# A change to a kernel

A Trainium2 kernel in Tile for eight cores. Each change is traced through the code before it is run; then its result is given, and at the end why.

## The inputs

From the reference program:

~~~python
D_MODEL = 2048
BATCH = 1
SEQ = 256
DEPTH = 1
GRID_W = 64
CTX_LEN = 256
EPS = 1e-6
N_MOD = 6
DN_HEADS = 8
DN_DK = 128
DN_DV = 128
DN_CONV = 5
DN_CHUNK = 64
MLA_HEADS = 8
MLA_Q_RANK = 512
MLA_KV_RANK = 256
MLA_NOPE = 128
MLA_ROPE = 64
MLA_V = 128
MLA_SCALE = (MLA_NOPE + MLA_ROPE) ** -0.5
Q_BLOCK = 128
ROPE_BASE = 10000.0
FN_GROUPS = 4
FN_GROUP_W = 256
N_BRANCH = 3
BRANCH_W = DN_HEADS * DN_DV
FF_HIDDEN = ((8 * D_MODEL + 3 * 256 - 1) // (3 * 256)) * 256
DN_QKV_W = DN_HEADS * (2 * DN_DK + DN_DV)
DN_Z_W = DN_HEADS * DN_DV
FN_W = FN_GROUPS * FN_GROUP_W
IN_SPLITS = (DN_QKV_W, DN_Z_W, 2 * DN_HEADS, 2 * DN_HEADS, MLA_Q_RANK, MLA_KV_RANK, MLA_ROPE, FN_W, N_BRANCH * D_MODEL)
N_IN = sum(IN_SPLITS)
kernel_name = "hybrid_dit_deltanet_fnet_mla"
_drawn_inputs = setup_float32
def setup_float32(seed: int = 0) -> dict:
    key = jax.random.key(0)
    ks = jax.random.split(key, 20)
    f32 = jnp.float32
    nrm = lambda k, shape, scale: jax.random.normal(k, shape, f32) * scale
    dt = jnp.exp(jax.random.uniform(ks[10], (DEPTH, 2, DN_HEADS), f32, minval=math.log(1e-3), maxval=math.log(1e-1)))
    return {
        "x": nrm(ks[0], (BATCH, SEQ, D_MODEL), 1.0),
        "c": nrm(ks[1], (BATCH, D_MODEL), 1.0),
        "ctx": nrm(ks[2], (BATCH, CTX_LEN, D_MODEL), 1.0),
        "c_ctx": nrm(ks[3], (D_MODEL,), 1.0),
        "w_ada": nrm(ks[4], (DEPTH, D_MODEL, N_MOD * D_MODEL), 0.5 * D_MODEL ** -0.5),
        "b_ada": nrm(ks[5], (DEPTH, N_MOD * D_MODEL), 0.02),
        "norm_g": 1.0 + nrm(ks[6], (DEPTH, 4, D_MODEL), 0.05),
        "w_in": nrm(ks[7], (DEPTH, D_MODEL, N_IN), D_MODEL ** -0.5),
        "dn_conv": nrm(ks[8], (DEPTH, DN_CONV, DN_QKV_W), DN_CONV ** -0.5),
        "dn_a_log": jnp.log(jax.random.uniform(ks[9], (DEPTH, 2, DN_HEADS), f32, minval=1.0, maxval=16.0)),
        "dn_dt_bias": dt + jnp.log(-jnp.expm1(-dt)),
        "dn_norm_g": 1.0 + nrm(ks[11], (DEPTH, DN_DV), 0.05),
        "mla_q_norm_g": 1.0 + nrm(ks[12], (DEPTH, MLA_Q_RANK), 0.05),
        "mla_kv_norm_g": 1.0 + nrm(ks[13], (DEPTH, MLA_KV_RANK), 0.05),
        "w_uq": nrm(ks[14], (DEPTH, MLA_Q_RANK, MLA_HEADS * (MLA_NOPE + MLA_ROPE)), MLA_Q_RANK ** -0.5),
        "w_ukv": nrm(ks[15], (DEPTH, MLA_KV_RANK, MLA_HEADS * (MLA_NOPE + MLA_V)), MLA_KV_RANK ** -0.5),
        "w_branch": nrm(ks[16], (DEPTH, N_BRANCH, BRANCH_W, D_MODEL), BRANCH_W ** -0.5),
        "w_out": nrm(ks[17], (DEPTH, D_MODEL, D_MODEL), D_MODEL ** -0.5),
        "w_ffn_in": nrm(ks[18], (DEPTH, D_MODEL, 2 * FF_HIDDEN), D_MODEL ** -0.5),
        "w_ffn_out": nrm(ks[19], (DEPTH, FF_HIDDEN, D_MODEL), FF_HIDDEN ** -0.5),
    }
def setup_float32(seed=0):
    import zlib
    import numpy as np
    out = dict(_drawn_inputs(seed))
    spreads = {}
    factors = {'dn_norm_g': 5.722, 'mla_q_norm_g': 8.0, 'mla_kv_norm_g': 8.0}
    for name, (base, spread) in spreads.items():
        noise = np.random.default_rng([zlib.crc32(name.encode()), seed]).standard_normal(out[name].shape)
        drawn = base * np.exp(spread * noise) if base else spread * noise
        out[name] = __import__('jax').numpy.asarray(drawn.astype(out[name].dtype))
    for name, factor in factors.items():
        out[name] = (out[name] * factor).astype(out[name].dtype)
    return out
def setup_inputs():
    return {k: jnp.asarray(v).astype(jnp.bfloat16) for k, v in setup_float32(0).items()}
~~~

## The kernel

This version passes the check below. Parts that the changes do not touch are left out, as marked.

~~~python
import math
import ml_dtypes
import numpy as np
import concourse.bass as bass
from concourse import mybir
BF = mybir.dt.bfloat16
F32 = mybir.dt.float32
AF = mybir.ActivationFunctionType
ALU = mybir.AluOpType
GRP = [list(range(8))]
EPS = 1e-6
NEG = -30000.0
MS = 108
def input_shard_spec():
    return {}
def _consts():
    i = np.arange(128)
    J, I = i[:, None], i[None, :]
    ident = np.eye(128)
    ones = np.ones((128, 128))
    tri = [(J <= I) * 1.0, (J >= I) * 1.0]
# ... lines 22 to 26 left out
        same = (J // (2 * s)) == (I // (2 * s))
# ... lines 28 to 34 left out
    krs = np.zeros((128, 128))
    for k in range(64):
        krs[44 + k, k] = 1.0
        blk, off = k // 16, k % 16
        if blk in (0, 2):
# ... lines 40 to 42 left out
    dup = np.zeros((128, 128))
# ... lines 44 to 52 left out
    cs = np.zeros((128, 512))
# ... lines 54 to 57 left out
    C, S = np.cos(w) / 16.0, np.sin(w) / 16.0
    dl = np.concatenate([C, S], 1).reshape(2, 128, 512).transpose(1, 0, 2).reshape(128, 1024)
    mq = np.zeros((128, 8))
    mkv = np.zeros((128, 8))
# ... lines 62 to 87 left out
def kernel(tc, ins, outs):
# ... lines 89 to 94 left out
    NEARLY = 256
    pid = nc.sync.partition_id()
    pida = nc.scalar.partition_id()
    V, A, T, G = nc.vector, nc.scalar, nc.tensor, nc.gpsimd
# ... lines 99 to 105 stand in the diff
            return pp.tile(shape, dt, name=name, tag="m", bufs=2)
        def psF(shape, dt=F32, name="pf"):
            return pp.tile(shape, dt, name=name, tag="f", bufs=2)
        def st(shape, dt=BF, name="t", tag=None, bufs=1):
            return sb.tile(shape, dt, name=name, tag=tag or name, bufs=bufs)
        OVB, OVC, OVD, OVE = 52608, 68992, 93568, 109952
        def ov(shape, name, off, dt=BF):
            return wp.tile(shape, dt, name=name, offset=off)
# ... lines 114 to 117 left out
        wuq = ov([MS, 6, 256], "wuq", 142720)
        wkv = st([MS, 3, 256], name="wkv")
        gqk = st([MS, 9], name="gqk")
# ... lines 121 to 123 left out
        xsl = [ov([128, 2, 4, 128], f"xsl{l}", 122240 + 2048 * l) for l in range(6)]
# ... lines 125 to 130 left out
        def cst(n, a=0, b=None):
            o, w = off[n]
            return const[:, o + a:o + (w if b is None else b)]
        xc = st([128, 4, 256], name="xc")
        A.dma_start(out=cstg[0:16, :], in_=ins["c"][0].rearrange("(k f) -> k f", f=128))
        A.dma_start(out=cstg[16:32, :], in_=ins["c_ctx"].rearrange("(k f) -> k f", f=128))
        A.dma_start(out=const[:, 0:NEARLY], in_=c_dram[:, 0:NEARLY])
# ... lines 138 to 146 left out
        A.dma_start(out=stage[123:124, :], in_=ins["dn_norm_g"][:, :])
# ... lines 148 to 154 left out
        def gate(dst, src):
            G.tensor_copy(dst, src)
# ... lines 157 to 169 left out
        lsc = st([128, 1], F32, name="lsc")
# ... lines 171 to 175 left out
        one = st([128, 1], F32, name="one")
        V.memset(one[:], 1.0)
        ident, ones = cst("ident"), cst("ones")
        def rsqrt(out, in_, n, tmp, bias=None):
            A.activation(tmp, in_, AF.Ln, bias=epst[0:tmp.shape[0], :], scale=1.0 / n)
            A.activation(out, tmp, AF.Exp, bias=zero[0:tmp.shape[0], :] if bias is None else bias[0:tmp.shape[0], :], scale=-0.5)
        def sigm(out, in_, tmp):
            A.activation(tmp, in_, AF.Exp, scale=-1.0)
            A.activation(tmp, tmp, AF.Ln, bias=one[0:tmp.shape[0], :])
            A.activation(out, tmp, AF.Exp, scale=-1.0)
        def allgather(dst, src, pat="R p f -> S p R f"):
            with tc.collective(replica_groups=GRP, shared_outs=[dst], sems=1) as cc:
                n = cc.remote_dma_broadcast_einops(dst, src, remote_sem=cc.sems[0], repeat=pat)
                cc.wait_inc(cc.sems[0], n, acquire=[dst])
        cnt = [0]
        def evac(out, in_):
            cnt[0] += 1
            if cnt[0] % 2:
                A.copy(out, in_)
            else:
                V.tensor_copy(out, in_)
# ... lines 197 to 204 left out
        misc = ov([MS, 8, 512], "misc", OVE)
# ... lines 206 to 223 left out
        KO = [2 * r + t for t in range(2) for r in range(8)]
        def hT(k, a, b):
            return hTt[k % 2][:, k // 2, a:b]
        def proj(ps, w, a=0, b=512):
            for n, k in enumerate(KO):
                T.matmul(ps, lhsT=w[:, k, :], rhs=hT(k, a, b), start=n == 0, stop=n == 15)
        misc_s = st([MS, 512], name="misc_s")
        with tc.collective(replica_groups=GRP, shared_outs=[ssa[:], hTt[0][:], hTt[1][:], misc[:]], sems=4) as cc:
            ccx = [cc]
            def bcast(i, dst, src, cc=None):
                cc = cc or ccx[0]
                n = cc.remote_dma_broadcast_einops(dst, src, remote_sem=cc.sems[i], repeat="R p f -> S p R f")
                cc.wait_inc(cc.sems[i], n, acquire=[dst])
# ... lines 237 to 270 left out
            w_v = wload("w_v", pid * 128 + 2048, 128, 11648)
# ... lines 272 to 285 left out
        ukv = ins["w_ukv"][0]
        uqc, ukc = bass.ds(pid * 192, 192), bass.ds(pid * 256, 256)
        gq, gkv = ins["mla_q_norm_g"][0], ins["mla_kv_norm_g"][0]
        col = lambda v: v.rearrange("(p o) -> p o", o=1)
# ... lines 290 to 303 stand in the diff
        nc.sync.dma_start(out=wuq[:, 1:5, 0:192], in_=uq[76:508, uqc].rearrange("(r p) c -> p r c", p=MS))
        nc.sync.dma_start(out=wuq[0:4, 5, 0:192], in_=uq[508:512, uqc])
        nc.sync.dma_start(out=wkv[4:108, 0, :], in_=ukv[0:104, ukc])
        nc.sync.dma_start(out=wkv[:, 1, :], in_=ukv[104:212, ukc])
        nc.sync.dma_start(out=wkv[0:44, 2, :], in_=ukv[212:256, ukc])
        dwt = st([128, 2, 2, 128], name="dwt")
        nc.sync.dma_start(out=dwt[:], in_=dw_dram[bass.ds((pid % 2) * 128, 128), :].rearrange("p (a b c) -> p a b c", a=2, b=2))
        ada25 = []
        def ada_load(s):
            t_ = ov([128, 16, 256], f"ada{s + 2}", OVB + 8192 * (s % 2))
            nc.sync.dma_start(out=t_[:, 0:8, :], in_=ada_src(s + 2, 0, 8))
            nc.sync.dma_start(out=t_[:, 8:16, :], in_=ada_src(s + 2, 8, 16))
            ada25.append(t_)
        ada_load(0)
        ada_load(1)
        w_g = [wload(f"w_g{b}", pid * 256 + 5984 + b * 2048, 256, 28032 + 8192 * b, ksplit=2) for b in range(3)]
        def m2(s0, m2p):
            for s in (s0, s0 + 1):
                for t in range(2):
                    for k in range(16):
                        T.matmul(m2p[:, s - s0, t:t + 1], lhsT=ada25[s][:, k, t * 128:(t + 1) * 128], rhs=scv[:, k, 0:1], start=k == 0, stop=k == 15)
            V.tensor_tensor(m2s[:, s0:s0 + 2, :], m2p[:], bv[:, 2 + s0:4 + s0, :], op=ALU.add)
        m2s = st([128, 4, 2], F32, name="m2s")
        act = {}
        nrm = {}
        qps_, accs, sgs, nrms = {1: kp}, {}, {}, {}
        def qkv_mm(j, w):
# ... lines 331 to 337 stand in the diff
            for tap in ts:
                sft = tap - 2
                lo, hi = max(0, -sft), 256 - max(0, sft)
# ... lines 341 to 347 stand in the diff
            V.tensor_tensor(act[j][:], accs[j][:].rearrange("p a t -> p (a t)"), sgs[j][:], op=ALU.mult)
        def l2a(j):
            sq = st([128, 512], name="sq", tag="sq", bufs=2)
# ... lines 351 to 357 stand in the diff
            V.tensor_tensor(nrm[j][:], act[j][:], nrms[j][:], op=ALU.mult)
        def totok(src, dst):
            tp = psD([128, 4, 128], BF, name="tp2")
            for c in range(4):
                T.transpose(tp[:, c, :], src[:, c * 128:(c + 1) * 128], ident)
# ... lines 363 to 369 stand in the diff
        taps(1, 1, 3, 0, 4)
        sig(1)
        bps = psD([128, 4, 4], name="bps")
        for c in range(4):
# ... lines 374 to 386 left out
        A.activation(ea[:], alog[:], AF.Exp)
        gbf = st([128, 4, 2], name="gbf")
        V.scalar_tensor_tensor(gbf[:], in0=sp8[:, :, 2:4], scalar=-1.0, in1=ea[:].unsqueeze(1).to_broadcast([128, 4, 2]), op0=ALU.mult, op1=ALU.mult)
        lnb = st([128, 4, 2], name="lnb")
# ... lines 391 to 396 stand in the diff
        T.matmul(gps[:, 1, :, :].rearrange("p c d -> p (c d)"), lhsT=ones, rhs=gbf[:].rearrange("p c d -> p (c d)"), start=True, stop=True)
        ngc = st([128, 4, 2], F32, name="ngc")
        V.tensor_scalar(ngc[:], gps[:, 0], -1.0, None, op0=ALU.mult)
        egc = st([128, 4, 2], F32, name="egc")
        A.activation(egc[:], gps[:, 0], AF.Exp)
        bege = st([128, 4, 2], F32, name="bege")
        V.tensor_tensor(bege[:], egc[:], beta[:], op=ALU.mult)
        kdec = st([128, 4, 2], F32, name="kdec")
        V.tensor_tensor(kdec[:], gps[:, 1], ngc[:], op=ALU.add)
        A.activation(kdec[:], kdec[:], AF.Exp)
        egl = st([128, 4, 2], F32, name="egl")
# ... lines 408 to 422 stand in the diff
            msk = cst("ms", d * 128, d * 128 + 128)
            for c in range(4):
                T.matmul(rb[:, c, :], lhsT=gbf[:, c, d:d + 1].to_broadcast([128, 128]), rhs=tri, start=True, stop=False)
                T.matmul(rb[:, c, :], lhsT=lnb[:, c, d:d + 1].to_broadcast([128, 128]), rhs=ident, start=False, stop=False)
                T.matmul(rb[:, c, :], lhsT=ident, rhs=msk, start=False, stop=True)
# ... lines 428 to 436 stand in the diff
        taps(2, 0, 4)
        sig(2)
        l2b(0)
# ... lines 440 to 447 stand in the diff
        V.tensor_tensor(b0[:], AT[:], lvm0.unsqueeze(2).to_broadcast([128, 2, 4, 128]), op=ALU.mult)
        TT = ov([128, 2, 4, 128], "TT", OVC + 12288)
        idb = ident.unsqueeze(1).unsqueeze(1).to_broadcast([128, 2, 4, 128])
        V.tensor_tensor(TT[:], idb, b0[:], op=ALU.subtract)
        Tm = ov([128, 2, 4, 128], "Tm", OVC + 14336)
        for d in range(2):
            tp = psD([128, 4, 128], BF, name="tp3")
# ... lines 455 to 524 stand in the diff
        V.memset(zb[:], 0.0)
        T.matmul(opt[:].rearrange("p c t -> p (c t)"), lhsT=ident, rhs=zb[:], start=True, stop=False)
        S = [None, None]
# ... lines 528 to 533 stand in the diff
                T.matmul(vp[:], lhsT=TT[:, d, c, :], rhs=Vb[:, c, d, :], start=True, stop=step == 0)
                if step:
                    T.matmul(vp[:], lhsT=nwT[:, d, c, :], rhs=S[d][:], start=False, stop=True)
                vn = st([128, 128], name="vn", tag="vn", bufs=4)
                if d:
# ... lines 539 to 575 stand in the diff
        orr = ov([128, 256], "orr", OVC + 18432 + 1024, F32)
        rsqrt(orr[:], op_[:], 128, orl[:])
        rz = ov([128, 256], "rz", OVC + 18432 + 2048, F32)
        V.tensor_tensor(rz[:], orr[:], zs[:], op=ALU.mult)
# ... lines 580 to 717 stand in the diff
        h2a = [ov([128, 8, 256], f"h2a{ct}", OVB + 8192 + 4096 * ct) for ct in range(2)]
        cc5 = tc.collective(replica_groups=GRP, shared_outs=[m_a[0][:], m_a[1][:], sta[:], h2a[0][:], h2a[1][:]], sems=5)
        ccx[0] = cc5.__enter__()
        acc2 = [None, None]
        for b in (1, 2, 0):
            for ct in range(2):
                Pb = psF([128, 256], name="Pb")
                for r in range(8):
                    src = ydn_a[:, r, :] if b == 0 else yfm_a[:, r, (b - 1) * 256:b * 256]
# ... lines 727 to 736 left out
        m2(2, psF([128, 2, 2], name="m2q"))
# ... lines 738 to 757 left out
        for tt in range(2):
            xo = xc[:, 2 + tt, :]
            xa_ = st([128, 256], F32, name="xa", tag="xa", bufs=2)
            V.tensor_tensor(xa_[:], xo, a3r, op=ALU.mult)
            xa.append(xa_)
# ... lines 763 to 768 stand in the diff
                for r in range(8):
                    T.matmul(Y[tt][:], lhsT=m_a[ct][:, r, tt * 128:(tt + 1) * 128], rhs=wo[:, 2 * r + ct, :], start=ct + r == 0, stop=ct + r == 8)
        stt = st([128, 2, 3], F32, name="stt")
        yg, ya = [], []
        tail_order = tc.manual_schedule(engines={DVE})
        tail_order.__enter__()
        for tt in range(2):
# ... lines 776 to 785 left out
        for tt in range(2):
# ... lines 787 to 800 left out
        r2 = st([128, 2], F32, name="r2")
# ... lines 802 to 806 left out
        for tt in range(2):
# ... lines 808 to 810 left out
        for ct in range(2):
# ... lines 812 to 819 left out
        cc5.__exit__(None, None, None)
        tail_order.__exit__(None, None, None)
        for tt in range(2):
# ... lines 823 to 828 stand in the diff
                V.tensor_copy(wmx[:, 2 * q:2 * q + 2, :].rearrange("p k (g c) -> p k g c", g=2), wfi[q][:, :, :, 640:704])
        hid = ov([128, 6, 256], "hid", 118144)
        V.memset(hid[:, 5, :], 0.0)
# ... lines 832 to 864 left out
        def ffo(tt, js, start, stop):
            for j in js:
                kp = 64 if j == 5 else 128
# ... lines 868 to 876 stand in the diff
                tc.manual_schedule(engines={DVE}):
            ccx[0] = cc
            for tt in range(2):
# ... lines 880 to 893 left out
~~~

## The check

Each version is built for the chip and then run in the instruction-level simulator with its race detector on. The run must end, and the outputs must be finite and agree with the reference within bounds. A version can fail by a data race, a semaphore race, a deadlock, NaN or inf, wrong values, a read of memory that it has not written, or a refusal by the build. The simulator fills memory that was never written with NaN and refuses most reads of bytes that still belong to an earlier tile. Tile gives a tile its slot at its first write; tiles of one tag take their slots in the order in which the code first writes them, while other ready work may be reordered; a deadlock over slots is found when the kernel is built. The race detector takes semaphore waits and drains, with what follows from them, as order. Queue order serves between TensorE's matmuls and transposes, except in the row-tile case below; on another engine it does not order a compute instruction's write after an earlier compute instruction's read, whatever the distance. It also counts as data races, when nothing orders them, two engines on one PSUM bank and 32-partition quadrant, reads included; two matmuls from different row tiles of one tiling mode into one bank and quadrant; and two Pool instructions in which different Q7 cores both read or both write the same 16 partitions, the cores being counted from each operand's start partition. A wait on an engine's compute instruction covers its earlier compute instructions. Most reads of SBUF or PSUM bytes last written under another tensor's name are refused, padding included.

## Change 1, to the kernel above

~~~diff
--- before.py
+++ after.py
@@ -99,7 +99,7 @@
     DVE = mybir.EngineType.DVE
     with tc.sbuf_pool(name="wp", bufs=1) as wp, tc.sbuf_pool(name="sb", bufs=1) as sb, \
             tc.psum_pool(name="ps", bufs=3) as pp, \
-            tc.manual_schedule(engines={mybir.EngineType.SP}):
+            tc.manual_schedule(engines={mybir.EngineType.SP, mybir.EngineType.PE}):
         def psD(shape, dt=F32, name="pd"):
             return pp.tile(shape, dt, name=name, tag="d", bufs=3)
         def psM(shape, dt=F32, name="pm"):
@@ -290,14 +290,14 @@
         alog = st([128, 2], name="alog")
         dtb = st([128, 2], name="dtb")
         with tc.issue_after(last_act.ins):
+            A.dma_start(out=alog[:], in_=ins["dn_a_log"][0][:, bass.ds(pida, 1)].rearrange("d o -> (d o)").partition_broadcast(128))
+            A.dma_start(out=dtb[:], in_=ins["dn_dt_bias"][0][:, bass.ds(pida, 1)].rearrange("d o -> (d o)").partition_broadcast(128))
             A.dma_start(out=gqk[32:108, 0:1], in_=col(gq[0:76]))
             A.dma_start(out=gqk[:, 1:5], in_=gq[76:508].rearrange("(r p) -> p r", p=MS))
             A.dma_start(out=gqk[0:4, 5:6], in_=col(gq[508:512]))
             A.dma_start(out=gqk[4:108, 6:7], in_=col(gkv[0:104]))
             A.dma_start(out=gqk[:, 7:8], in_=col(gkv[104:212]))
             A.dma_start(out=gqk[0:44, 8:9], in_=col(gkv[212:256]))
-            A.dma_start(out=alog[:], in_=ins["dn_a_log"][0][:, bass.ds(pida, 1)].rearrange("d o -> (d o)").partition_broadcast(128))
-            A.dma_start(out=dtb[:], in_=ins["dn_dt_bias"][0][:, bass.ds(pida, 1)].rearrange("d o -> (d o)").partition_broadcast(128))
         w_z = wload("w_z", pid * 128 + 3072, 128, 15744)
         w_u = wload("w_u", (pid // 2) * 256 + 4960, 256, 19840, ksplit=2)
         nc.sync.dma_start(out=wuq[32:108, 0, 0:192], in_=uq[0:76, uqc])
@@ -331,7 +331,7 @@
             qps_[j] = psF([128, 512], name="qp")
             proj(qps_[j][:], w)
         def tap0(j):
-            accs[j] = ov([128, 2, 256], f"acc{j}", OVC + 18432 if j == 2 else 134528 + 2048 * j, F32)
+            accs[j] = ov([128, 2, 256], f"acc{j}", (7552, 0, 5504)[j], F32)
             A.activation(accs[j][:], qps_[j][:].rearrange("p (a t) -> p a t", a=2), AF.Copy, scale=vec[:, 110 + 5 * j:111 + 5 * j])
         def taps(j, *ts):
             pv, acc = qps_[j][:].rearrange("p (a t) -> p a t", a=2), accs[j]
@@ -341,7 +341,7 @@
                 V.scalar_tensor_tensor(acc[:, :, lo:hi], in0=pv[:, :, lo + sft:hi + sft], scalar=vec[:, 108 + 5 * j + tap:109 + 5 * j + tap],
                                        in1=acc[:, :, lo:hi], op0=ALU.mult, op1=ALU.add)
         def sig(j):
-            sgs[j] = ov([128, 512], f"sg_{j}", 138624, F32)
+            sgs[j] = ov([128, 512], f"sg_{j}", 9600, F32)
             sigm(sgs[j][:], accs[j][:].rearrange("p a t -> p (a t)"), sgs[j][:])
         def silu(j):
             act[j] = st([128, 512], name=f"act{j}")
@@ -351,7 +351,7 @@
             V.tensor_tensor(sq[:], act[j][:], act[j][:], op=ALU.mult)
             sp_ = psD([128, 512], name="sp_")
             T.matmul(sp_[:], lhsT=ones, rhs=sq[:], start=True, stop=True)
-            nrms[j] = ov([128, 512], f"rn{j}", 140672, F32)
+            nrms[j] = ov([128, 512], f"rn{j}", 3456, F32)
             rsqrt(nrms[j][:], sp_[:], 1.0, nrms[j][:], bias=lqs if j == 0 else None)
         def l2b(j):
             nrm[j] = st([128, 512], name=f"nrm{j}")
@@ -363,7 +363,168 @@
             evac(dst[:], tp[:])
         ktok = ov([128, 4, 128], "ktok", 118144)
         vtok = ov([128, 4, 128], "vtok", 119168)
+        yfm = st([128, 2, 256], name="yfm")
+        tg = st([128, 3, 2, 256], name="tg")
+        zs = st([128, 256], F32, name="zs")
+        wfi = {}
+        def load_wfi(q):
+            t_ = ov([128, 2, 2, 704], f"wfi{q}", 5632 * q)
+            return t_
+        def dma_wfi(*qs):
+            for q in qs:
+                t_ = wfi[q] = wfi.get(q) or load_wfi(q)
+                for gu in range(2):
+                    nc.sync.dma_start(out=t_[:, :, gu, :], in_=ins["w_ffn_in"][0][q * 256:(q + 1) * 256, bass.ds(pid * 704 + gu * 5632, 704)].rearrange("(k p) c -> p k c", p=128))
+        def mms(ps, n, fn, cost=1.0):
+            for i in range(n):
+                l_, r_ = fn(i)
+                T.matmul(ps, lhsT=l_, rhs=r_, start=i == 0, stop=i == n - 1)
+                yield cost
+        def gate_mm(gp, b, ct):
+            return mms(gp[:, ct, :], 16, lambda i: (w_g[b][:, KO[i], ct * 128:(ct + 1) * 128], hT(KO[i], 256, 512)))
+        def filler():
+            for r in range(6):
+                G.tensor_scalar(wuq[:, r, 0:192], wuq[:, r, 0:192], gqk[:, r:r + 1], None, op0=ALU.mult)
+            for r in range(3):
+                G.tensor_scalar(wkv[:, r, :], wkv[:, r, :], gqk[:, 6 + r:7 + r], None, op0=ALU.mult)
+            for blk in range(4):
+                sblk, sgn = (blk + 1, -1.0) if blk in (0, 2) else (blk - 1, 1.0)
+                G.tensor_scalar(wuq[:, :, 192 + blk * 16:208 + blk * 16], wuq[:, :, 128 + sblk * 16:144 + sblk * 16], sgn, None, op0=ALU.mult)
+            krp = psM([128, 512], name="krp")
+            T.matmul(krp[:], lhsT=cst("krs")[0:MS], rhs=misc[:, 7, :], start=True, stop=True)
+            krm = st([128, 512], name="krm")
+            V.tensor_tensor(krm[:], krp[:], cst("cs"), op=ALU.mult)
+            yield 2
+            zp = psF([128, 256], name="zp")
+            yield from mms(zp[:], 16, lambda i: (w_z[:, KO[i], :], hT(KO[i], 256, 512)))
+            zsg = st([128, 256], F32, name="zsg")
+            sigm(zsg[:], zp[:], zsg[:])
+            V.tensor_tensor(zs[:], zp[:], zsg[:], op=ALU.mult)
+            rqp = psM([128, 256], name="rqp")
+            yield from mms(rqp[:], 6, lambda r: (cst("mq", r, r + 1)[0:MS].to_broadcast([MS, 128]), sqq[:, r, :]))
+            rq = ov([128, 256], "rq", OVC + 21504, F32)
+            rsqrt(rq[:], rqp[:], 512, rq[:], bias=lsc)
+            csr = ov([128, 256], "csr", OVC + 22528, F32)
+            V.tensor_tensor(csr[:], rq[:], cst("cs", 256, 512), op=ALU.mult)
+            rkp = psM([128, 512], name="rkp")
+            yield from mms(rkp[:], 3, lambda r: (cst("mkv", 5 + r, 6 + r)[0:MS].to_broadcast([MS, 128]), sqk[:, r, :]), 2)
+            rk = ov([128, 512], "rk", 140672, F32)
+            rsqrt(rk[:], rkp[:], 256, rk[:])
+            rtp = psM([128, 4], name="rtp")
+            for t in range(4):
+                yield from mms(rtp[:, t:t + 1], 3, lambda r: (sqk[:, r, t * 128:(t + 1) * 128], cst("mkv", 5 + r, 6 + r)[0:MS]), 0.2)
+            rt = st([128, 4], F32, name="rt")
+            rsqrt(rt[:], rtp[:], 256, rt[:])
+            U = st([128, 2, 256], name="U")
+            def u_mm(t):
+                up = psF([128, 256], name="up")
+                yield from mms(up[:], 16, lambda i: (hT(KO[i], 256 + t * 128, 384 + t * 128), w_u[:, KO[i], :]))
+                evac(U[:, t, :], up[:])
+            yield from u_mm(0)
+            krp2 = psM([128, 512], name="krp2")
+            T.matmul(krp2[:], lhsT=cst("dup"), rhs=krm[:], start=True, stop=True)
+            krr = st([128, 512], name="krr")
+            A.copy(krr[:], krp2[:])
+            yield 2
+            qps = psM([128, 2, 256], name="qps")
+            for m in range(2):
+                yield from mms(qps[:, m, :], 6, lambda r: (wuq[:, r, m * 128:(m + 1) * 128], misc[:, r, 256:512]))
+            qn = st([128, 256], name="qn")
+            qr = st([128, 256], name="qr")
+            V.tensor_tensor(qn[:], qps[:, 0, :], rq[:], op=ALU.mult)
+            V.tensor_tensor(qr[:], qps[:, 1, :], csr[:], op=ALU.mult)
+            knp = psM([128, 512], name="knp")
+            yield from mms(knp[:], 3, lambda r: (wkv[:, r, 0:128], misc[:, 5 + r, :]), 2)
+            kn = ov([128, 512], "kn", OVC + 23552)
+            V.tensor_tensor(kn[:], knp[:], rk[:], op=ALU.mult)
+            vps2 = psM([128, 4, 128], name="vps2")
+            for t in range(4):
+                yield from mms(vps2[:, t, :], 3, lambda r: (misc[:, 5 + r, t * 128:(t + 1) * 128], wkv[:, r, 128:256]), 0.5)
+            va = st([128, 4, 128], name="va")
+            for t in range(4):
+                A.activation(va[:, t, :], vps2[:, t, :], AF.Copy, scale=rt[:, t:t + 1])
+            yield from u_mm(1)
+            pn = {}
+            def soft(qt):
+                qs = slice(qt * 128, qt * 128 + 128)
+                sp = psM([128, 512], name="sp")
+                T.matmul(sp[:], lhsT=qn[:, qs], rhs=kn[:], start=True, stop=False)
+                yield 2
+                T.matmul(sp[:], lhsT=qr[:, qs], rhs=krr[:], start=False, stop=True)
+                yield 2
+                nmx = st([128, 1], F32, name="nmx", tag="nmx", bufs=2)
+                V.tensor_reduce(nmx[:], sp[:], axis=mybir.AxisListType.X, op=ALU.max, negate=True)
+                pe_ = st([128, 512], name="pe_", tag="kB", bufs=4)
+                sm = st([128, 1], F32, name="sm", tag="sm", bufs=2)
+                A.activation(pe_[:], sp[:], AF.Exp, bias=nmx[:], accum_out=sm[:])
+                ri = st([128, 1], F32, name="ri", tag="ri", bufs=2)
+                V.reciprocal(ri[:], sm[:])
+                pn[qt] = st([128, 512], name="pn", tag="kB", bufs=4)
+                V.tensor_scalar(pn[qt][:], pe_[:], ri[:], None, op0=ALU.mult)
+            pts = {}
+            def ptr(qt):
+                ptp = psM([128, 4, 128], BF, name="ptp")
+                for t in range(4):
+                    T.transpose(ptp[:, t, :], pn[qt][:, t * 128:(t + 1) * 128], ident)
+                    yield 0.5
+                pts[qt] = st([128, 4, 128], name="pt", tag="pt", bufs=2)
+                evac(pts[qt][:], ptp[:])
+            def pv(qt):
+                ap_ = psM([128, 128], name="ap_")
+                yield from mms(ap_[:], 4, lambda t: (va[:, t, :], pts[qt][:, t, :]), 0.5)
+                evac(yfm[:, 1, qt * 128:qt * 128 + 128], ap_[:])
+            dl = cst("dl").rearrange("p (l f) -> p l f", l=2)
+            V1 = ov([128, 2, 512], "V1", OVC + 16384)
+            def fp_mm(w_):
+                fp = psF([128, 512], name="fp")
+                yield from mms(fp[:], 2, lambda t: (U[:, t, w_ * 128:(w_ + 1) * 128], dl[:, t, :]), 2)
+                evac(V1[:, w_, :], fp[:])
+            yield from soft(0)
+            yield from fp_mm(0)
+            yield from soft(1)
+            yield from fp_mm(1)
+            m2(0, psF([128, 2, 2], name="m2p"))
+            ada_load(2)
+            ada_load(3)
+            yield 12
+            gp = psF([128, 2, 256], name="gp")
+            g0 = gate_mm(gp, 0, 0)
+            yield from g0
+            yield from ptr(0)
+            g1 = gate_mm(gp, 0, 1)
+            for _ in range(6):
+                yield next(g1)
+            yield from ptr(1)
+            yield from pv(0)
+            fy = psF([128, 256], name="fy")
+            yield from mms(fy[:], 4, lambda i: (dwt[:, i // 2, i % 2, :], V1[:, i // 2, (i % 2) * 256:(i % 2) * 256 + 256]))
+            evac(yfm[:, 0, :], fy[:])
+            for _ in range(6):
+                yield next(g1)
+            yield from pv(1)
+            yield from g1
+            evac(tg[:, 0], gp[:])
+            for b in (1, 2):
+                gp = psF([128, 2, 256], name="gp")
+                for ct in range(2):
+                    yield from gate_mm(gp, b, ct)
+                evac(tg[:, b], gp[:])
+        fq = filler()
+        def fill(n):
+            while n > 0:
+                try:
+                    n -= next(fq)
+                except StopIteration:
+                    return
+        FL = 4
+        sqq = ov([MS, 6, 256], "sqq", 134528)
+        sqk = ov([MS, 3, 512], "sqk", 137600)
+        G.tensor_tensor(sqq[:], misc[:, 0:6, 256:512], misc[:, 0:6, 256:512], op=ALU.mult)
+        G.tensor_tensor(sqk[:], misc[:, 5:8, :], misc[:, 5:8, :], op=ALU.mult)
         qkv_mm(0, w_q)
+        qps_[2] = psF([128, 512], name="qp")
+        for n, k in enumerate(KO[:8]):
+            T.matmul(qps_[2][:], lhsT=w_v[:, k, :], rhs=hT(k, 0, 512), start=n == 0, stop=False)
         qkv_order = tc.manual_schedule(engines={DVE})
         qkv_order.__enter__()
         tap0(1)
@@ -391,6 +552,8 @@
         V.tensor_scalar(lnb[:], sp8[:, :, 0:2], -1.0, None, op0=ALU.mult)
         beta = st([128, 4, 2], F32, name="beta")
         A.activation(beta[:], sp8[:, :, 0:2], AF.Exp, scale=-1.0)
+        for n, k in enumerate(KO[8:]):
+            T.matmul(qps_[2][:], lhsT=w_v[:, k, :], rhs=hT(k, 0, 512), start=False, stop=n == 7)
         gps = psD([128, 2, 4, 2], name="gps")
         for d in range(2):
             T.matmul(gps[:, 0, :, d], lhsT=cst("tri", d * 128, d * 128 + 128), rhs=gbf[:, :, d], start=True, stop=True)
@@ -408,15 +571,12 @@
         A.activation(egl[:], gps[:, 1], AF.Exp)
         silu(1)
         l2a(1)
-        qkv_mm(2, w_v)
         taps(0, 3, 0, 4)
         l2b(1)
         kT = nrm[1]
+        dma_wfi(0, 1)
         AT = ov([128, 2, 4, 128], "AT", OVC + 6144)
-        gk = psD([128, 4, 128], name="gk")
-        for c in range(4):
-            kc = kT[:, c * 128:(c + 1) * 128]
-            T.matmul(gk[:, c, :], lhsT=kc, rhs=kc, start=True, stop=True)
+        e1s = []
         for d in range(2):
             rb = psD([128, 4, 128], name="rb")
             tri = cst("tri", d * 128, d * 128 + 128)
@@ -428,9 +588,18 @@
             e1 = st([128, 4, 128], name="e1", tag="kA", bufs=4)
             for c in range(4):
                 A.activation(e1[:, c, :], rb[:, c, :], AF.Exp, bias=ngc[:, c, d:d + 1])
-            V.tensor_tensor(AT[:, d], gk[:], e1[:], op=ALU.mult)
+            e1s.append(e1)
+        fill(8)
+        gk = psD([128, 4, 128], name="gk")
+        for c in range(4):
+            kc = kT[:, c * 128:(c + 1) * 128]
+            T.matmul(gk[:, c, :], lhsT=kc, rhs=kc, start=True, stop=True)
+        for d in range(2):
+            V.tensor_tensor(AT[:, d], gk[:], e1s[d][:], op=ALU.mult)
+        totok(kT, ktok)
         sig(0)
         tap0(2)
+        fill(8)
         taps(2, 1, 3)
         silu(0)
         l2a(0)
@@ -440,8 +609,9 @@
         silu(2)
         qT, vT = nrm[0], act[2]
         qkv_order.__exit__(None, None, None)
-        totok(kT, ktok)
-        totok(vT, vtok)
+        Vb = ov([128, 4, 2, 128], "Vb", OVC)
+        Kb = ov([128, 4, 2, 128], "Kb", OVC + 2048)
+        Kd = ov([128, 4, 2, 128], "Kd", OVC + 4096)
         lvm0 = cst("lev0").rearrange("p (d i) -> p d i", d=2)
         lvm = cst("lev").rearrange("p (l d i) -> p l d i", l=6, d=2)
         b0 = ov([128, 2, 4, 128], "BT0", OVC + 10240)
@@ -455,70 +625,82 @@
             for c in range(4):
                 T.transpose(tp[:, c, :], TT[:, d, c, :], ident)
             A.copy(Tm[:, d], tp[:])
+            fill(5)
         def cols(ap, s, par):
             return ap.rearrange("p c (n two s) -> p (c n) two s", two=2, s=s)[:, :, par, :]
         def cols1(ap, s, par):
             return ap.rearrange("p (n two s) -> p n two s", two=2, s=s)[:, :, par, :]
         for l in range(1, 7):
             s = 1 << l
+            xs = xsl[l - 1]
             for d in range(2):
                 src, dst = d, 1 - d
-                xs = xsl[l - 1]
                 xp = psD([128, 4, 64], name="xp")
                 for c in range(4):
                     T.matmul(xp[:, c, :], lhsT=AT[:, d, c, :], rhs=cols1(Tm[:, d, c, :], s, src), start=True, stop=True)
                 V.tensor_tensor(xs[:, d].rearrange("p c (n two s) -> p c n two s", two=2, s=s)[:, :, :, src, :], xp[:].rearrange("p c (n s) -> p c n s", s=s),
                                 lvm[:, l - 1, d, :].rearrange("p (n s) -> p n s", s=s).unsqueeze(1).to_broadcast([128, 4, 64 // s, s]), op=ALU.mult)
+                fill(FL)
+            for d in range(2):
+                src, dst = d, 1 - d
                 if l < 6:
                     tq = psD([128, 4, 64], name="tq")
                     T.matmul(tq[:].rearrange("p c i -> p (c i)"), lhsT=ident, rhs=cols(Tm[:, d], s, src), start=True, stop=False)
                     for c in range(4):
                         T.matmul(tq[:, c, :], lhsT=TT[:, d, c, :], rhs=cols1(xs[:, d, c, :], s, src), start=False, stop=c == 3)
-                np_ = psD([128, 4, 64], name="np_")
-                T.matmul(np_[:].rearrange("p c i -> p (c i)"), lhsT=ident, rhs=cols(TT[:, d], s, dst), start=True, stop=False)
-                for c in range(4):
-                    T.matmul(np_[:, c, :], lhsT=xs[:, d, c, :], rhs=cols1(TT[:, d, c, :], s, dst), start=False, stop=c == 3)
-                if l < 6:
                     o_, i_ = cols(Tm[:, d], s, src), tq[:].rearrange("p c (n s) -> p (c n) s", s=s)
                     if d:
                         V.tensor_copy(o_, i_)
                     else:
                         A.copy(o_, i_)
+                np_ = psD([128, 4, 64], name="np_")
+                T.matmul(np_[:].rearrange("p c i -> p (c i)"), lhsT=ident, rhs=cols(TT[:, d], s, dst), start=True, stop=False)
+                for c in range(4):
+                    T.matmul(np_[:, c, :], lhsT=xs[:, d, c, :], rhs=cols1(TT[:, d, c, :], s, dst), start=False, stop=c == 3)
                 A.copy(cols(TT[:, d], s, dst), np_[:].rearrange("p c (n s) -> p (c n) s", s=s))
-        Vb = ov([128, 4, 2, 128], "Vb", OVC)
-        Kb = ov([128, 4, 2, 128], "Kb", OVC + 2048)
-        Kd = ov([128, 4, 2, 128], "Kd", OVC + 4096)
-        for dst, src, scl in ((Kb, ktok, bege), (Vb, vtok, beta), (Kd, ktok, kdec)):
-            V.tensor_tensor(dst[:], src[:].unsqueeze(2).to_broadcast([128, 4, 2, 128]), scl[:].unsqueeze(3).to_broadcast([128, 4, 2, 128]), op=ALU.mult)
-        QKT = ov([128, 2, 2, 128], "QKT", 120192)
-        qTe = ov([128, 2, 2, 128], "qTe", 121216)
-        qg = psD([128, 2, 128], name="qg")
-        for c in range(2):
-            tt = slice(256 + c * 128, 384 + c * 128)
-            T.matmul(qg[:, c, :], lhsT=kT[:, tt], rhs=qT[:, tt], start=True, stop=True)
-        rb2 = psD([128, 2, 2, 128], name="rb2")
-        rbg = psD([128, 2, 2, 128], name="rbg")
-        for d in range(2):
-            tri = cst("tri", d * 128, d * 128 + 128)
-            for c in range(2):
-                gl = gbf[:, 2 + c, d:d + 1].to_broadcast([128, 128])
-                T.matmul(rb2[:, d, c, :], lhsT=gl, rhs=tri, start=True, stop=False)
-                T.matmul(rb2[:, d, c, :], lhsT=ident, rhs=cst("mi", d * 128, d * 128 + 128), start=False, stop=True)
-                T.matmul(rbg[:, d, c, :], lhsT=gl, rhs=tri, start=True, stop=True)
-        e2 = st([128, 2, 2, 128], name="e2", tag="kA", bufs=4)
-        for d in range(2):
-            for c in range(2):
-                A.activation(e2[:, d, c, :], rb2[:, d, c, :], AF.Exp, bias=ngc[:, 2 + c, d:d + 1])
-        eg = st([128, 2, 2, 128], name="eg", tag="kA", bufs=4)
-        A.activation(eg[:], rbg[:], AF.Exp)
-        V.tensor_tensor(QKT[:], e2[:], qg[:].unsqueeze(1).to_broadcast([128, 2, 2, 128]), op=ALU.mult)
-        V.tensor_tensor(qTe[:], eg[:], qT[:, 256:512].rearrange("p (c t) -> p c t", c=2).unsqueeze(1).to_broadcast([128, 2, 2, 128]), op=ALU.mult)
+                fill(FL)
+            if l == 2:
+                totok(vT, vtok)
+                for dst, src, scl in ((Kb, ktok, bege), (Vb, vtok, beta), (Kd, ktok, kdec)):
+                    V.tensor_tensor(dst[:], src[:].unsqueeze(2).to_broadcast([128, 4, 2, 128]), scl[:].unsqueeze(3).to_broadcast([128, 4, 2, 128]), op=ALU.mult)
+            if l == 3:
+                QKT = ov([128, 2, 2, 128], "QKT", 120192)
+                qTe = ov([128, 2, 2, 128], "qTe", 121216)
+                qg = psD([128, 2, 128], name="qg")
+                for c in range(2):
+                    tt = slice(256 + c * 128, 384 + c * 128)
+                    T.matmul(qg[:, c, :], lhsT=kT[:, tt], rhs=qT[:, tt], start=True, stop=True)
+                rb2 = psD([128, 2, 2, 128], name="rb2")
+                rbg = psD([128, 2, 2, 128], name="rbg")
+                for d in range(2):
+                    tri = cst("tri", d * 128, d * 128 + 128)
+                    for c in range(2):
+                        gl = gbf[:, 2 + c, d:d + 1].to_broadcast([128, 128])
+                        T.matmul(rb2[:, d, c, :], lhsT=gl, rhs=tri, start=True, stop=False)
+                        T.matmul(rb2[:, d, c, :], lhsT=ident, rhs=cst("mi", d * 128, d * 128 + 128), start=False, stop=True)
+                        T.matmul(rbg[:, d, c, :], lhsT=gl, rhs=tri, start=True, stop=True)
+                e2 = st([128, 2, 2, 128], name="e2", tag="kA", bufs=4)
+                for d in range(2):
+                    for c in range(2):
+                        A.activation(e2[:, d, c, :], rb2[:, d, c, :], AF.Exp, bias=ngc[:, 2 + c, d:d + 1])
+                eg = st([128, 2, 2, 128], name="eg", tag="kA", bufs=4)
+                A.activation(eg[:], rbg[:], AF.Exp)
+                V.tensor_tensor(QKT[:], e2[:], qg[:].unsqueeze(1).to_broadcast([128, 2, 2, 128]), op=ALU.mult)
+                V.tensor_tensor(qTe[:], eg[:], qT[:, 256:512].rearrange("p (c t) -> p c t", c=2).unsqueeze(1).to_broadcast([128, 2, 2, 128]), op=ALU.mult)
+        wb = {}
+        for b in (1, 2, 0):
+            wb[b] = ov([128, 8, 256], f"wb{b}", 122240 + 4096 * b)
+            nc.sync.dma_start(out=wb[b][:], in_=ins["w_branch"][0][b][:, bass.ds(pid * 256, 256)].rearrange("(k p) c -> p k c", p=128))
         nwT = ov([128, 2, 4, 128], "nwT", OVC + 8192)
         for d in range(2):
             wps = psD([128, 4, 128], name="wps")
             for c in range(4):
                 T.matmul(wps[:, c, :], lhsT=Kb[:, c, d, :], rhs=TT[:, d, c, :], start=True, stop=True)
-            A.activation(nwT[:, d], wps[:], AF.Copy, scale=-1.0)
+            if d:
+                V.tensor_scalar(nwT[:, d], wps[:], -1.0, None, op0=ALU.mult)
+            else:
+                A.activation(nwT[:, d], wps[:], AF.Copy, scale=-1.0)
+        fill(4)
         opt = pp.tile([128, 2, 128], F32, name="opt", tag="o", bufs=1)
         ops = [opt[:, c, :] for c in range(2)]
         zb = st([128, 256], name="zb")
@@ -528,6 +710,7 @@
         order = ((0, 1, 2, 3), (1, 0, 3, 2))
         nacc = [0, 0]
         for step in range(4):
+            vns = []
             for d in range(2):
                 c = order[d][step]
                 vp = psD([128, 128], name="vp")
@@ -539,37 +722,30 @@
                     A.copy(vn[:], vp[:])
                 else:
                     V.tensor_copy(vn[:], vp[:])
+                vns.append(vn)
+            fill(4)
+            for d in range(2):
+                c = order[d][step]
+                vn = vns[d]
+                if step < 3:
+                    dp = psD([128, 128], name="dp")
+                    T.matmul(dp[:], lhsT=Kd[:, c, d, :], rhs=vn[:], start=True, stop=True)
                 if step >= 2:
                     c2 = c - 2
                     T.matmul(ops[c2], lhsT=S[d][:], rhs=qTe[:, d, c2, :], start=False, stop=False)
                     T.matmul(ops[c2], lhsT=vn[:], rhs=QKT[:, d, c2, :], start=False, stop=sum(nacc) == 3)
                     nacc[c2] += 1
                 if step < 3:
-                    dp = psD([128, 128], name="dp")
-                    T.matmul(dp[:], lhsT=Kd[:, c, d, :], rhs=vn[:], start=True, stop=True)
                     Sn = st([128, 128], name="S", tag="S", bufs=4)
                     if step == 0:
                         V.tensor_copy(Sn[:], dp[:])
                     else:
                         V.scalar_tensor_tensor(Sn[:], in0=S[d][:], scalar=egl[:, c, d:d + 1], in1=dp[:], op0=ALU.mult, op1=ALU.add)
                     S[d] = Sn
-        m2(0, psF([128, 2, 2], name="m2p"))
-        ada_load(2)
-        ada_load(3)
-        wb = {}
-        for b in (1, 2, 0):
-            wb[b] = ov([128, 8, 256], f"wb{b}", 122240 + 4096 * b)
-            nc.sync.dma_start(out=wb[b][:], in_=ins["w_branch"][0][b][:, bass.ds(pid * 256, 256)].rearrange("(k p) c -> p k c", p=128))
-        wo = ov([128, 16, 256], "wo", 134528)
-        nc.sync.dma_start(out=wo[:], in_=ins["w_out"][0][:, bass.ds(pid * 256, 256)].rearrange("(k p) c -> p k c", p=128))
-        zp = psF([128, 256], name="zp")
-        proj(zp[:], w_z, 256, 512)
-        zsg = st([128, 256], F32, name="zsg")
-        sigm(zsg[:], zp[:], zsg[:])
-        zs = st([128, 256], F32, name="zs")
-        V.tensor_tensor(zs[:], zp[:], zsg[:], op=ALU.mult)
+            fill(4)
         osq = st([128, 2, 128], name="osq")
         A.activation(osq[:], opt[:], AF.Square)
+        fill(4)
         op_ = psD([128, 256], name="op_")
         T.matmul(op_[:], lhsT=ones, rhs=osq[:].rearrange("p c t -> p (c t)"), start=True, stop=True)
         orl = ov([128, 256], "orl", OVC + 18432 + 0, F32)
@@ -580,138 +756,23 @@
         ydn = st([128, 256], name="ydn")
         for c in range(2):
             V.scalar_tensor_tensor(ydn[:, c * 128:(c + 1) * 128], in0=ops[c], scalar=vec[:, 123:124], in1=rz[:, c * 128:(c + 1) * 128], op0=ALU.mult, op1=ALU.mult)
-        yfm = st([128, 2, 256], name="yfm")
-        wq_r = wuq[:]
-        for r in range(6):
-            G.tensor_scalar(wuq[:, r, 0:192], wuq[:, r, 0:192], gqk[:, r:r + 1], None, op0=ALU.mult)
-        for r in range(3):
-            G.tensor_scalar(wkv[:, r, :], wkv[:, r, :], gqk[:, 6 + r:7 + r], None, op0=ALU.mult)
-        for blk in range(4):
-            sblk, sgn = (blk + 1, -1.0) if blk in (0, 2) else (blk - 1, 1.0)
-            G.tensor_scalar(wuq[:, :, 192 + blk * 16:208 + blk * 16], wuq[:, :, 128 + sblk * 16:144 + sblk * 16], sgn, None, op0=ALU.mult)
-        sqq = ov([MS, 6, 256], "sqq", 0)
-        sqk = ov([MS, 3, 512], "sqk", 3072)
-        G.tensor_tensor(sqq[:], misc[:, 0:6, 256:512], misc[:, 0:6, 256:512], op=ALU.mult)
-        G.tensor_tensor(sqk[:], misc[:, 5:8, :], misc[:, 5:8, :], op=ALU.mult)
-        rqp = psM([128, 256], name="rqp")
-        for r in range(6):
-            T.matmul(rqp[:], lhsT=cst("mq", r, r + 1)[0:MS].to_broadcast([MS, 128]), rhs=sqq[:, r, :], start=r == 0, stop=r == 5)
-        rql = ov([128, 256], "rql", 10240, F32)
-        rq = ov([128, 256], "rq", 11264, F32)
-        rsqrt(rq[:], rqp[:], 512, rql[:], bias=lsc)
-        rkp = psM([128, 512], name="rkp")
-        for r in range(3):
-            T.matmul(rkp[:], lhsT=cst("mkv", 5 + r, 6 + r)[0:MS].to_broadcast([MS, 128]), rhs=sqk[:, r, :], start=r == 0, stop=r == 2)
-        rkl = ov([128, 512], "rkl", 6144, F32)
-        rk = ov([128, 512], "rk", 8192, F32)
-        rsqrt(rk[:], rkp[:], 256, rkl[:])
-        rtp = psM([128, 4], name="rtp")
-        for t in range(4):
-            for r in range(3):
-                T.matmul(rtp[:, t:t + 1], lhsT=sqk[:, r, t * 128:(t + 1) * 128], rhs=cst("mkv", 5 + r, 6 + r)[0:MS], start=r == 0, stop=r == 2)
-        rtl = st([128, 4], F32, name="rtl")
-        rt = st([128, 4], F32, name="rt")
-        rsqrt(rt[:], rtp[:], 256, rtl[:])
-        qps = psM([128, 2, 256], name="qps")
-        for m in range(2):
-            for r in range(6):
-                T.matmul(qps[:, m, :], lhsT=wuq[:, r, m * 128:(m + 1) * 128], rhs=misc[:, r, 256:512], start=r == 0, stop=r == 5)
-        csr = ov([128, 256], "csr", 12288, F32)
-        V.tensor_tensor(csr[:], rq[:], cst("cs", 256, 512), op=ALU.mult)
-        qn = st([128, 256], name="qn")
-        qr = st([128, 256], name="qr")
-        V.tensor_tensor(qn[:], qps[:, 0, :], rq[:], op=ALU.mult)
-        V.tensor_tensor(qr[:], qps[:, 1, :], csr[:], op=ALU.mult)
-        knp = psM([128, 512], name="knp")
-        for r in range(3):
-            T.matmul(knp[:], lhsT=wkv[:, r, 0:128], rhs=misc[:, 5 + r, :], start=r == 0, stop=r == 2)
-        kn = ov([128, 512], "kn", 13312)
-        V.tensor_tensor(kn[:], knp[:], rk[:], op=ALU.mult)
-        vps2 = psM([128, 4, 128], name="vps2")
-        for t in range(4):
-            for r in range(3):
-                T.matmul(vps2[:, t, :], lhsT=misc[:, 5 + r, t * 128:(t + 1) * 128], rhs=wkv[:, r, 128:256], start=r == 0, stop=r == 2)
-        va = ov([128, 4, 128], "va", 14336)
-        for t in range(4):
-            A.activation(va[:, t, :], vps2[:, t, :], AF.Copy, scale=rt[:, t:t + 1])
-        krp = psM([128, 512], name="krp")
-        T.matmul(krp[:], lhsT=cst("krs")[0:MS], rhs=misc[:, 7, :], start=True, stop=True)
-        krm = st([128, 512], name="krm")
-        V.tensor_tensor(krm[:], krp[:], cst("cs"), op=ALU.mult)
-        krp2 = psM([128, 512], name="krp2")
-        T.matmul(krp2[:], lhsT=cst("dup"), rhs=krm[:], start=True, stop=True)
-        krr = st([128, 512], name="krr")
-        A.copy(krr[:], krp2[:])
-        for qt in range(2):
-            qs = slice(qt * 128, qt * 128 + 128)
-            sp = psM([128, 512], name="sp")
-            T.matmul(sp[:], lhsT=qn[:, qs], rhs=kn[:], start=True, stop=False)
-            T.matmul(sp[:], lhsT=qr[:, qs], rhs=krr[:], start=False, stop=True)
-            nmx = st([128, 1], F32, name="nmx", tag="nmx", bufs=2)
-            V.tensor_reduce(nmx[:], sp[:], axis=mybir.AxisListType.X, op=ALU.max, negate=True)
-            pe_ = st([128, 512], name="pe_", tag="kB", bufs=4)
-            sm = st([128, 1], F32, name="sm", tag="sm", bufs=2)
-            A.activation(pe_[:], sp[:], AF.Exp, bias=nmx[:], accum_out=sm[:])
-            ri = st([128, 1], F32, name="ri", tag="ri", bufs=2)
-            V.reciprocal(ri[:], sm[:])
-            pn = st([128, 512], name="pn", tag="kB", bufs=4)
-            V.tensor_scalar(pn[:], pe_[:], ri[:], None, op0=ALU.mult)
-            ptp = psM([128, 4, 128], BF, name="ptp")
-            for t in range(4):
-                T.transpose(ptp[:, t, :], pn[:, t * 128:(t + 1) * 128], ident)
-            pt = st([128, 4, 128], name="pt", tag="kB", bufs=4)
-            evac(pt[:], ptp[:])
-            ap_ = psM([128, 128], name="ap_")
-            for t in range(4):
-                T.matmul(ap_[:], lhsT=va[:, t, :], rhs=pt[:, t, :], start=t == 0, stop=t == 3)
-            evac(yfm[:, 1, qs], ap_[:])
-        U = st([128, 2, 256], name="U")
-        for t in range(2):
-            up = psF([128, 256], name="up")
-            for n, k in enumerate(KO):
-                T.matmul(up[:], lhsT=hT(k, 256 + t * 128, 384 + t * 128), rhs=w_u[:, k, :], start=n == 0, stop=n == 15)
-            evac(U[:, t, :], up[:])
-        dl = cst("dl").rearrange("p (l f) -> p l f", l=2)
-        V1 = ov([128, 2, 512], "V1", OVC + 16384)
-        for w_ in range(2):
-            fp = psF([128, 512], name="fp")
-            for t in range(2):
-                T.matmul(fp[:], lhsT=U[:, t, w_ * 128:(w_ + 1) * 128], rhs=dl[:, t, :], start=t == 0, stop=t == 1)
-            evac(V1[:, w_, :], fp[:])
-        fy = psF([128, 256], name="fy")
-        for w_ in range(2):
-            for ri_ in range(2):
-                T.matmul(fy[:], lhsT=dwt[:, w_, ri_, :], rhs=V1[:, w_, ri_ * 256:(ri_ + 1) * 256], start=w_ + ri_ == 0, stop=w_ + ri_ == 2)
-        evac(yfm[:, 0, :], fy[:])
         yfm_a = ov([128, 8, 512], "yfm_a", OVE)
         ydn_a = ov([128, 8, 256], "ydn_a", 118144)
+        fill(24)
         with tc.collective(replica_groups=GRP, shared_outs=[yfm_a[:], ydn_a[:]], sems=2) as cc:
             ccx[0] = cc
             bcast(0, yfm_a[:], yfm[:].rearrange("p b t -> p (b t)"))
             bcast(1, ydn_a[:], ydn[:])
-        tg = st([128, 3, 2, 256], name="tg")
-        for b in range(3):
-            gp = psF([128, 2, 256], name="gp")
-            for ct in range(2):
-                for n, k in enumerate(KO):
-                    T.matmul(gp[:, ct, :], lhsT=w_g[b][:, k, ct * 128:(ct + 1) * 128], rhs=hT(k, 256, 512), start=n == 0, stop=n == 15)
-            evac(tg[:, b], gp[:])
+        fill(1000)
+        dma_wfi(2, 3)
+        wo = ov([128, 16, 256], "wo", 134528)
+        gate(wo[0:1, 0:1, 0:2], ydn_a[0:1, 0:1, 0:2])
+        nc.sync.dma_start(out=wo[:], in_=ins["w_out"][0][:, bass.ds(pid * 256, 256)].rearrange("(k p) c -> p k c", p=128))
+        dma_wfi(4, 5)
         acts(SILU)
         tc.keep_in_program_order(A.activation(tg[:], tg[:], AF.Tanh, scale=0.5))
         acts(LNEXP)
         V.tensor_scalar(tg[:], tg[:], 0.5, 0.5, op0=ALU.mult, op1=ALU.add)
-        wfi = []
-        for q in range(8):
-            t_ = ov([128, 2, 2, 704], f"wfi{q}", 5632 * q)
-            for gu in range(2):
-                nc.sync.dma_start(out=t_[:, :, gu, :], in_=ins["w_ffn_in"][0][q * 256:(q + 1) * 256, bass.ds(pid * 704 + gu * 5632, 704)].rearrange("(k p) c -> p k c", p=128))
-            wfi.append(t_)
-        wfo = ov([128, 8, 6, 256], "wfo", OVC)
-        for r2 in range(4):
-            sl = ins["w_ffn_out"][0][r2 * 1408:(r2 + 1) * 1408, bass.ds(pid * 256, 256)].rearrange("(r x) c -> r x c", r=2)
-            for r in range(2):
-                nc.sync.dma_start(out=wfo[:, 2 * r2 + r, 0:5, :], in_=sl[r, 0:640, :].rearrange("(j p) c -> p j c", p=128))
-            nc.sync.dma_start(out=wfo[0:64, 2 * r2:2 * r2 + 2, 5, :], in_=sl[:, 640:704, :].rearrange("r p c -> p r c"))
         mo = [st([128, 256], name=f"mo{ct}") for ct in range(2)]
         m_a = [ov([128, 8, 256], f"m_a{ct}", OVB + 4096 * ct) for ct in range(2)]
         sta = st([128, 8, 6], F32, name="sta")
@@ -763,6 +824,9 @@
             xg_ = st([128, 256], F32, name="xg", tag="xg", bufs=2)
             V.tensor_tensor(xg_[:], xo, gm1r, op=ALU.mult)
             xg.append(xg_)
+        wfi[6] = load_wfi(6)
+        gate(wfi[6][0:1, 0, 0:1, 0:2], m_a[1][0:1, 0:1, 0:2])
+        dma_wfi(6, 7)
         Y = [psM([128, 256], name=f"Y{tt}") for tt in range(2)]
         for ct in range(2):
             for tt in range(2):
@@ -823,6 +887,13 @@
             x1_ = ov([128, 256], f"x1_{tt}", OVE + 6144 + 1024 * tt, F32)
             V.scalar_tensor_tensor(x1_[:], in0=yg[tt][:], scalar=r1[:, tt:tt + 1], in1=xc[:, 2 + tt, :], op0=ALU.mult, op1=ALU.add)
             x1.append(x1_)
+        wfo = ov([128, 8, 6, 256], "wfo", OVC)
+        gate(wfo[0:1, 0, 0:1, 0:2], h2a[1][0:1, 0:1, 0:2])
+        for r2 in range(4):
+            sl = ins["w_ffn_out"][0][r2 * 1408:(r2 + 1) * 1408, bass.ds(pid * 256, 256)].rearrange("(r x) c -> r x c", r=2)
+            for r in range(2):
+                nc.sync.dma_start(out=wfo[:, 2 * r2 + r, 0:5, :], in_=sl[r, 0:640, :].rearrange("(j p) c -> p j c", p=128))
+            nc.sync.dma_start(out=wfo[0:64, 2 * r2:2 * r2 + 2, 5, :], in_=sl[:, 640:704, :].rearrange("r p c -> p r c"))
         wmx = ov([128, 16, 128], "wmx", 142720)
         with tc.issue_after(last_mo.ins):
             for q in range(8):
@@ -868,9 +939,8 @@
                 for r in range(8):
                     T.matmul(Y2[tt][:], lhsT=hid_a[j][0:kp, r, tt * 128:(tt + 1) * 128], rhs=wfo[0:kp, r, j, :],
                              start=start and j == js[0] and r == 0, stop=stop and j == js[-1] and r == 7)
-        with tc.manual_schedule(engines={mybir.EngineType.PE}):
-            ffo(0, (5, 0, 1, 2, 3, 4), True, True)
-            ffo(1, (5, 0, 1, 2, 3, 4), True, True)
+        ffo(0, (5, 0, 1, 2, 3, 4), True, True)
+        ffo(1, (5, 0, 1, 2, 3, 4), True, True)
         s5a = [st([128, 8, 1], F32, name=f"s5a{tt}") for tt in range(2)]
         fin = [ov([128, 8, 256], f"fin{tt}", OVB + 4096 * tt) for tt in range(2)]
         with tc.collective(replica_groups=GRP, shared_outs=[s5a[0][:], fin[0][:], s5a[1][:], fin[1][:]], sems=4) as cc, \
~~~

### Trace

1. Hunks in order.
   - PE joins SP under `manual_schedule`.
   - The `alog`/`dtb` DMAs move up the ACT queue.
   - `accs` move to 7552/0/5504, `sgs` to 9600, `nrms` to 3456.
   - MLA, FNet, z and gate work becomes the generator `filler`. `wfi` becomes a dict loaded in parts. `sqq`/`sqk` go to 134528/137600.
   - The v projection is split around `bps`. `gk` moves after the `rb` pair. `dma_wfi(0, 1)` appears after `l2b(1)`.
   - The level loop splits into two `d` loops. `Vb/Kb/Kd` are written at l=2, `QKT/qTe` at l=3. The `wb` loads come earlier.
   - In the step loop `dp` precedes the `ops` matmuls.
   - `gate` writes precede the `wo`, `wfi[6]` and `wfo` loads.
   - The inner PE `manual_schedule` goes.

2. Is `yfm` complete when `bcast(0, yfm_a[:], yfm[:]...)` is traced? The filler's cost up to its last write is summed.
   - krp 2, zp 16 (18), rqp 6 (24), rkp 6 (30), rtp 2.4 (32.4), up 16 (48.4), krp2 2 (50.4).
   - qps 12 (62.4), knp 6 (68.4), vps2 6 (74.4), up 16 (90.4).
   - soft and fp, 4 each, four in all (106.4), then `yield 12` (118.4).
   - g0 16 (134.4), ptr 2, six of g1, ptr 2, pv 2 (146.4), fy 4 (150.4), six of g1 (156.4), pv 2 (158.4). The next `next` runs `evac(yfm[:, 1, ...])`.
   - Fills before the collective: 8+8, 5×2 (26), six levels × 4 × 4 = 96 (122), 4 (126), four steps × 8 = 32 (158), 4, then `fill(24)` (186).
   - 186 exceeds 159.4, so both halves of `yfm` are written before the broadcast. The rest is gate work, which `fill(1000)` finishes before `A.activation(tg[:], ...)`.

3. PSUM: d 3, m 2, f 2 and o 1 make 8 banks. With PE in order, does any tile's first write wait on a later PE instruction?
   - If `kp` holds an f slot (its line is left out), `kp` and q fill the tag, and v's first matmul waits for one. `taps(1, 1, 3, 0, 4)` reads an already computed `kp` on DVE, so that slot comes free without PE.
   - `zp` needs q's slot; `taps(0, 3, 0, 4)` stands before the first `fill(8)`. Two `fill(8)` reach only 14 of zp's 16 matmuls. By the next f tile, `up`, `taps(2, 0, 4)` is already issued.
   - `gp` and `fy` are two live f tiles, after `m2p` and both `fp` have been read.
   - In tag d, `qg, rb2, rbg` are three live at l=3, read before the next. In the step loop two `vp` are evacuated before `dp`. The `rb` pair and `gk` make three, with `gps` read earlier.
   - In tag m each tile's reader is written before the next but one. The printed order contains no cycle here.

4. Accumulation bits. Interleaved groups sit in different tiles, hence different banks. Within `qps`, `rtp`, `vps2` and `gp` one column group ends before the next group's `start`. The v group has `start` at n=0 only and `stop` in its second half; nothing else writes its bank. The Trainium skill's PSUM page says a starting matmul clears bits across its bank in the written quadrants, not in other banks.

5. Level loop. `tq` and `np_` both read TT before `A.copy(cols(TT[:, d]...))`. `np_` does not read Tm, so updating Tm earlier is harmless. Both directions' `xs` exist before the second loop, and the `d` halves are disjoint. In the step loop `ops` still reads the old `S[d]`, since `S[d] = Sn` is last.

6. Overlays, in bytes.
   - sqq 134528–137600, sqk to 140672, rk to 142720, where `wuq` begins.
   - V1 ends at OVC+18432; orl, orr and rz end at OVC+21504; rq, csr and kn end at OVC+24576 = OVD.
   - `ydn_a` 118144–122240 covers ktok, vtok, QKT and qTe, all read earlier. `yfm_a` covers `misc`, whose last reader is `vps2`, inside the 186 units.
   - wb covers xsl after level 6. `wo` follows the last reads of sqq, sqk and rk.

7. The sharpest place: `dma_wfi(0, 1)`. wfi0 is 0–5632 and wfi1 5632–11264. It is traced before `tap0(2)` (acc2, 5504–7552), while acc0 (7552–9600) is live, and before rn0 (3456–5504) and sg_0/sg_2 (9600–11648). If wfi0 took its place first, rn0 and acc2 could not be placed until the FFN had read it: a deadlock. Does it?
   - A place is taken at the first write. wfi0 must find 0–5632 free. acc1 holds 0–2048 from `tap0(1)` to `silu(1)`.
   - acc2 overlaps wfi0 in 5504–5632. `tap0(2)` needs only v's projection, whose last matmul precedes `gps` on the now ordered PE queue. On DVE, held in order, `silu(1)` follows `kdec`, which needs `gps`.
   - So `tap0(2)` is ready before `gps`, at a point where ACT's next program work waits on `gps`. ACT is not held to program order, so it can take `tap0(2)` there, before acc1 is released.
   - acc2 then blocks both wfi0 and wfi1 until `silu(2)`. By DVE order that is after `silu(0)` and `l2b(0)`, so acc0, rn0 and both sg tiles are finished. SP merely waits, and nothing up to `silu(2)` needs a later SP load.
   - Before acc1, the 0–5632 range presumably belongs to earlier weights; those lines are left out. The order closes on the likely schedule, not on every conceivable one.

8. SP afterwards. `ada_load(2)` waits for `m2(0, ...)`, whose tiles are loaded earlier in the queue. It is traced in level 6, before the `wb` loads. No SP wait depends on a later SP load.

9. Operands. `gate` is Pool, SBUF to SBUF, with matching [1, 1, 2] shapes. The new Pool multiplies touch no PSUM. `rsqrt` with `tmp` equal to `out` is elementwise in place. `V.tensor_scalar(nwT[:, 1], wps[:], -1.0, ...)` has one PSUM input. `pt` and `va` add about 3 KiB to `sb`; the total is not printed.

10. Weighing. Data order, filler counts and PSUM slots hold. The riskiest new access is the early wfi0/wfi1 load. The line that closes it is `tap0(2)`'s early readiness, given by the v matmuls placed before `gps`. The forecast is a pass, with a build-time slot deadlock as the chief alternative.

Verdict before the run: it passes the check (chance of passing: 62 in 100).

### Result

The version deadlocked.

~~~text
concourse.bass_interp.DeadlockException: Deadlock detected!
Tile idf_1546 (needed by I-1547, InstTensorCopy from kernel.py::805) is waiting for a slot of tag 'offset=105856 bytes=512 bufs=1 align_bytes=32' of pool 'wp' (bufs=1); live tiles on the bytes of that tag's free slots: hT1_179.
Tile onf_1548 (needed by I-1549, InstTensorCopy from kernel.py::807) is waiting for a slot of tag 'offset=106368 bytes=512 bufs=1 align_bytes=32' of pool 'wp' (bufs=1); live tiles on the bytes of that tag's free slots: hT1_179.
Tile wfi1_500 (needed by I-501, InstDMACopy from kernel.py::377) is waiting for a slot of tag 'offset=5632 bytes=5632 bufs=1 align_bytes=32' of pool 'wp' (bufs=1); live tiles on the bytes of that tag's free slots: acc0_447.
If tiles on the same bytes must be live at the same time, give one of them other bytes, for example with offset= or a larger ring window.
Core 0, ins I-502, InstDMACopy from kernel.py::377 deadlocked waiting for instruction I-501, InstDMACopy from kernel.py::377 to start in instruction I-502
Core 0, ins I-578, InstActivation from kernel.py::183 deadlocked waiting for instruction I-501, InstDMACopy from kernel.py::377 to start in instruction I-578
Core 0, ins I-579, InstActivation from kernel.py::184 deadlocked waiting for instruction I-578, InstActivation from kernel.py::183 to complete in instruction I-579
Core 0, ins I-580, InstActivation from kernel.py::185 deadlocked waiting for instruction I-579, InstActivation from kernel.py::184 to complete in instruction I-580
Core 0, ins I-582, InstActivation from kernel.py::335 deadlocked waiting for instruction I-501, InstDMACopy from kernel.py::377 to start in instruction I-582
Core 0, ins I-591, InstTensorScalarPtr from kernel.py::341 deadlocked waiting for instruction I-582, InstActivation from kernel.py::335 to complete in instruction I-591
[cut]
~~~

## Trying a fix

I-501, the first wfi1 load of `dma_wfi(0, 1)`, wants 5632–11264, where acc0 (7552–9600) is live. Tiles placed by offset keep overlapping first writes in program order. The call stands before `sig(0)` and `tap0(2)`, so I-578 (line 183, first write of sg_0, 9600–11648) and I-582 (line 335, first write of acc2, 5504–7552) both wait for I-501 to start. But acc0 is released only after `sig(0)` reads it and `silu(0)` consumes sg_0: a cycle. Step 7 assumed that ACT could take acc2 first; the traced order forbids that. The moved offsets and the early call set it off together. The idf and onf waits on hT1 look like followers, with their lines left out and the message cut. The load can be traced after `silu(2)`, the last user of these bytes.

~~~diff
--- before.py
+++ after.py
@@ -575,5 +575,4 @@
         l2b(1)
         kT = nrm[1]
-        dma_wfi(0, 1)
         AT = ov([128, 2, 4, 128], "AT", OVC + 6144)
         e1s = []
@@ -610,4 +609,5 @@
         qT, vT = nrm[0], act[2]
         qkv_order.__exit__(None, None, None)
+        dma_wfi(0, 1)
         Vb = ov([128, 4, 2, 128], "Vb", OVC)
         Kb = ov([128, 4, 2, 128], "Kb", OVC + 2048)
~~~

After `silu(2)` every acc, sg and rn tile is traced to its last use, so wfi0 and wfi1 only wait for finished work. The next SP loads, `ada_load(2)` and wb, come later in the trace and feed nothing before `silu(2)`. Byte totals do not change. Other printed overlays follow their earlier tenants. What remains is a second fault that the deadlock hid, in PE order, PSUM slots or the new gates. Chance of passing: 77 in 100.

The patched version passed the check.

The run confirms that tracing `dma_wfi(0, 1)` behind `silu(2)` clears the deadlock; the patched version was not run on a chip. It cures the fault for the check. It gives up only the earlier place of the wfi0 and wfi1 loads, ahead of the `rb` work; they still stand before the level loop, and the rest of the change stays. The first try guessed at left-out lines for the idf and onf waits. No other printed place needs mending.

## Why change 1 failed

Tiles placed by offset that overlap keep their first writes in program order, and each waits for the last use of the tiles written earlier on its bytes. Step 7's early `tap0(2)` was therefore never available.

`wfi0` (0–5632) broke the same rule: it also covers `rn0` (3456–5504) and the first 128 bytes of `acc2`. Both are first written later in the code and needed before the FFN reads `wfi0`. The move behind `silu(2)` mends that too.

Before the change the lines were safe twice over: the `acc`, `sg` and `rn` tiles lay at OVC + 18432 and from 134528 up, away from the `wfi` bytes, and the `wfi` loads were traced after the gate work.

On a chip. The build stops while the instructions are being ordered, so no program exists and nothing reaches a chip.

The trace in hindsight. Step 7 went wrong. It asked the right question ("If wfi0 took its place first ... a deadlock") and then closed it with "ACT is not held to program order, so it can take `tap0(2)` there". Freedom to reorder ready work does not let a tile pass one written earlier in the code on the same bytes.

It also staked everything on `acc2` getting in first. The printed lines gave a cycle without `acc2`, through `acc0` and `sg_0`: the step listed both as overlaps but never followed that pair. "SP merely waits, and nothing up to `silu(2)` needs a later SP load" missed that `sig(0)` needs the very load that SP is waiting to start.

Step 10 repeats the same closing line. The recount of step 2, 159.4 against 186, holds. The trace named no second fault, and the patched version showed none.

To carry over. When a load into a fixed-offset tile is moved earlier, list every tile on its bytes that is live at that line or first written later. If freeing a live one, or reaching the last use of the moved tile itself, needs one of the later ones, forecast a deadlock instead of relying on reordering to slip the later tile in first.
